# Rebalancing the norm squares between the scalar and vector engines, with reordered operand splits, table loads and first-unit matmuls

A Trainium2 kernel in raw Bass, reviewed for correctness before it was run.

## The reference

~~~python
import jax, jax.numpy as jnp
from jax import lax
import numpy as np
D_MODEL = 1024
BATCH = 1
SEQ = 256
DEPTH = 2
DEC_BATCH = 8
DEC_SEQ = 4
PAST_LEN = 2048
PAGE_SIZE = 128
CHUNK = 128
N_GROUPS_A = 8
D_A = 1024
GROUP_A = D_A // N_GROUPS_A
D_B = 1024
CONV_W = 3
D_PLE = 256
N_KEYS = 128
N_EXPERTS = N_KEYS * N_KEYS
PEER_HEADS = 8
D_QUERY = 256
D_HALF = D_QUERY // 2
TOPK = 16
PEER_BLOCK = 256
EPS = 1e-6
D_IN = 2 * D_A + 3 * D_B + 2 * D_MODEL
kernel_name = 'hybrid_gmlp_shortconv_peer_decoder_step'
def _rmsnorm(x, g):
    xf = x.astype(jnp.float32)
    y = xf * lax.rsqrt(jnp.mean(xf * xf, axis=-1, keepdims=True) + EPS)
    return (y * g.astype(jnp.float32)).astype(x.dtype)
def _chunk_gmlp(u, v, w_s, b_s):
    bsz, L, _ = v.shape
    n_chunks = -(-L // CHUNK)
    pad = n_chunks * CHUNK - L
    vp = jnp.pad(v, ((0, 0), (0, pad), (0, 0)))
    vc = vp.reshape(bsz, n_chunks, CHUNK, N_GROUPS_A, GROUP_A)
    mask = jnp.tril(jnp.ones((CHUNK, CHUNK), dtype=bool))
    w = jnp.where(mask[None], w_s, jnp.zeros_like(w_s))
    s = jnp.einsum('gts,bcsgd->bctgd', w, vc) + b_s.T[None, None, :, :, None]
    s = s.reshape(bsz, n_chunks * CHUNK, D_A)[:, :L]
    return u * s
def _short_conv(xc, prev, conv_w):
    L = xc.shape[1]
    xp = jnp.concatenate([prev.astype(xc.dtype), xc], axis=1)
    y = conv_w[0] * xp[:, :L] + conv_w[1] * xp[:, 1:L + 1] + conv_w[2] * xp[:, 2:]
    return y, xp[:, L:]
def _peer(h, w_q, k1, k2, u_tab, v_tab):
    bsz, L, d = h.shape
    T = bsz * L
    nb = -(-T // PEER_BLOCK)
    hf = jnp.pad(h.reshape(T, d), ((0, nb * PEER_BLOCK - T), (0, 0)))
    hb = hf.reshape(nb, PEER_BLOCK, d)
    def block_fn(xb):
        q = (xb @ w_q).reshape(PEER_BLOCK, PEER_HEADS, D_QUERY)
        s1 = jnp.einsum('thd,kd->thk', q[..., :D_HALF], k1).astype(jnp.float32)
        s2 = jnp.einsum('thd,kd->thk', q[..., D_HALF:], k2).astype(jnp.float32)
        t1, i1 = lax.top_k(s1, TOPK)
        t2, i2 = lax.top_k(s2, TOPK)
        cand = (t1[..., :, None] + t2[..., None, :]).reshape(PEER_BLOCK, PEER_HEADS, TOPK * TOPK)
        ts, ic = lax.top_k(cand, TOPK)
        e1 = jnp.take_along_axis(i1, ic // TOPK, axis=-1)
        e2 = jnp.take_along_axis(i2, ic % TOPK, axis=-1)
        eid = e1 * N_KEYS + e2
        g = jax.nn.softmax(ts, axis=-1)
        ue = u_tab[eid]
        a = jax.nn.gelu(jnp.einsum('thkd,td->thk', ue, xb).astype(jnp.float32))
        ve = v_tab[eid]
        return jnp.einsum('thk,thkd->td', (g * a).astype(xb.dtype), ve)
    out = lax.map(block_fn, hb).reshape(nb * PEER_BLOCK, d)[:T]
    return out.reshape(bsz, L, d)
def _layer(x, pe, conv_prev, ln1, w_in, ln_v, w_s, b_s, conv_w, w_a, w_b, w_o,
           ln2, w_q, k1, k2, u_tab, v_tab, ln3, w_pg, w_ple):
    h = _rmsnorm(x, ln1)
    z = h @ w_in
    idx = [D_A, 2 * D_A, 2 * D_A + D_B, 2 * D_A + 2 * D_B, 2 * D_A + 3 * D_B,
           2 * D_A + 3 * D_B + D_MODEL]
    u, v, bg, cg, xin, ga, gb = jnp.split(z, idx, axis=-1)
    u = jax.nn.gelu(u)
    v = _rmsnorm(jax.nn.gelu(v), ln_v)
    ya = _chunk_gmlp(u, v, w_s, b_s) @ w_a
    yc, conv_new = _short_conv(cg * xin, conv_prev, conv_w)
    yb = (bg * yc) @ w_b
    x = x + (jax.nn.sigmoid(ga) * ya + jax.nn.sigmoid(gb) * yb) @ w_o
    x = x + _peer(_rmsnorm(x, ln2), w_q, k1, k2, u_tab, v_tab)
    x = x + jax.nn.sigmoid(_rmsnorm(x, ln3) @ w_pg) * (pe @ w_ple)
    return x, v, conv_new
def setup_inputs(seed: int = 0) -> dict:
    key = jax.random.key(seed)
    ks = jax.random.split(key, 32)
    f32 = jnp.float32
    nrm = lambda k, s, sc: (jax.random.normal(k, s, f32) * sc).astype(f32)
    gain = lambda k, s: 1.0 + 0.02 * jax.random.normal(k, s, f32)
    return {
        'x_prompt': nrm(ks[0], (BATCH, SEQ, D_MODEL), 1.0),
        'x_sample': nrm(ks[1], (DEC_BATCH, DEC_SEQ, D_MODEL), 1.0),
        'state_conv': nrm(ks[2], (DEPTH, DEC_BATCH, CONV_W - 1, D_B), 1.0),
        'p_prompt': nrm(ks[3], (DEPTH, BATCH, SEQ, D_PLE), 1.0),
        'p_sample': nrm(ks[4], (DEPTH, DEC_BATCH, DEC_SEQ, D_PLE), 1.0),
        'ln1': gain(ks[5], (DEPTH, D_MODEL)),
        'w_in': nrm(ks[6], (DEPTH, D_MODEL, D_IN), D_MODEL ** -0.5),
        'ln_v': gain(ks[7], (DEPTH, D_A)),
        'w_s': nrm(ks[8], (DEPTH, N_GROUPS_A, CHUNK, CHUNK), CHUNK ** -0.5),
        'b_s': gain(ks[9], (DEPTH, N_GROUPS_A, CHUNK)),
        'conv_w': nrm(ks[10], (DEPTH, CONV_W, D_B), CONV_W ** -0.5),
        'w_a': nrm(ks[11], (DEPTH, D_A, D_MODEL), D_A ** -0.5),
        'w_b': nrm(ks[12], (DEPTH, D_B, D_MODEL), D_B ** -0.5),
        'w_o': nrm(ks[13], (DEPTH, D_MODEL, D_MODEL), D_MODEL ** -0.5),
        'ln2': gain(ks[14], (DEPTH, D_MODEL)),
        'w_q': nrm(ks[15], (DEPTH, D_MODEL, PEER_HEADS * D_QUERY), D_MODEL ** -0.5),
        'k1': nrm(ks[16], (DEPTH, N_KEYS, D_HALF), D_HALF ** -0.5),
        'k2': nrm(ks[17], (DEPTH, N_KEYS, D_HALF), D_HALF ** -0.5),
        'u_tab': nrm(ks[18], (DEPTH, N_EXPERTS, D_MODEL), D_MODEL ** -0.5),
        'v_tab': nrm(ks[19], (DEPTH, N_EXPERTS, D_MODEL), PEER_HEADS ** -0.5),
        'ln3': gain(ks[20], (DEPTH, D_MODEL)),
        'w_pg': nrm(ks[21], (DEPTH, D_MODEL, D_MODEL), D_MODEL ** -0.5),
        'w_ple': nrm(ks[22], (DEPTH, D_PLE, D_MODEL), D_PLE ** -0.5),
        'ln_f': gain(ks[23], (D_MODEL,)),
    }
def reference(x_prompt, x_sample, state_conv, p_prompt, p_sample, ln1, w_in, ln_v,
              w_s, b_s, conv_w, w_a, w_b, w_o, ln2, w_q, k1, k2, u_tab, v_tab,
              ln3, w_pg, w_ple, ln_f):
    conv_p0 = jnp.zeros((x_prompt.shape[0], CONV_W - 1, D_B), x_prompt.dtype)
    xp, xs = x_prompt, x_sample
    conv_prompt, conv_sample, v_sample = [], [], []
    for i in range(DEPTH):
        lp = (ln1[i], w_in[i], ln_v[i], w_s[i], b_s[i], conv_w[i], w_a[i], w_b[i], w_o[i],
              ln2[i], w_q[i], k1[i], k2[i], u_tab[i], v_tab[i], ln3[i], w_pg[i], w_ple[i])
        xp, _, cp = _layer(xp, p_prompt[i], conv_p0, *lp)
        xs, vs, cs = _layer(xs, p_sample[i], state_conv[i], *lp)
        conv_prompt.append(cp)
        conv_sample.append(cs)
        v_sample.append(vs)
    y_prompt = _rmsnorm(xp, ln_f)
    y_sample = _rmsnorm(xs, ln_f)
    return (y_prompt, y_sample, jnp.stack(conv_prompt), jnp.stack(conv_sample), jnp.stack(v_sample))
_drawn_inputs = setup_inputs
def setup_inputs(seed=0):
    import zlib
    import numpy as np
    out = dict(_drawn_inputs(seed))
    spreads = {}
    factors = {'ln3': 19.532, 'ln_f': 8.435}
    for name, (base, spread) in spreads.items():
        noise = np.random.default_rng([zlib.crc32(name.encode()), seed]).standard_normal(out[name].shape)
        drawn = base * np.exp(spread * noise) if base else spread * noise
        out[name] = __import__('jax').numpy.asarray(drawn.astype(out[name].dtype))
    for name, factor in factors.items():
        out[name] = (out[name] * factor).astype(out[name].dtype)
    return out
~~~

## The kernel before

This version passed the check below.

Parts that the change does not touch are left out, as marked.

~~~python
import concourse.bass as bass
from concourse import mybir
from contextlib import ExitStack
P = 128
DEPTH = 2
D = 1024
C = D // P
SEQ, DEC_B, DEC_S = 256, 8, 4
DEC = DEC_B * DEC_S
T = SEQ + DEC
CHUNK = 128
GROUPS = 8
HEADS = 8
KEYS = 128
TOPK = 16
D_PLE = 256
CP = D_PLE // P
EPS = 1e-6
TILES = SEQ // P
PER_BLOCK = P // DEC
S_BLOCKS = HEADS // PER_BLOCK
BLOCKS = S_BLOCKS + TILES * HEADS
PAIRS = BLOCKS // 2
PICKS = S_BLOCKS * TOPK
RING = 3
N_EXPERTS = KEYS * KEYS
W_SCALE = 32768.0
W_TINY = 2.0 ** -24
EXT = 2 + SEQ + DEC_B * (2 + DEC_S)
SEGS = ["v", "u", "c", "x", "b", "ga", "gb"]
Q_A = 14
Q_B = 16
Q_O = 18
Q_Q = 20
Q_U = 24
Q_V = Q_U + KEYS // 4
Q_PLE = Q_V + KEYS // 4
Q_PG = Q_PLE + 1
QUADS = Q_PG + 2
UNITS = 4 * QUADS
U_MIX = 16
GROUP = 4
N_GROUPS = SEQ // GROUP
PER_QUAD = N_GROUPS // U_MIX
U_ONLY = 3
U_TOP = KEYS // 4 - U_ONLY - U_MIX
N_FINE = 4 * (U_TOP + U_ONLY)
LOWS = KEYS + 1
E_MIX = 4 * (U_TOP + U_ONLY)
EVACS = UNITS - KEYS - 2 * 4
NORMS = 4
SQUARES = 4 * C
V_BANK = [0, 1, 2, 3, 5, 6, 7, 4]
OUT_BANK = [4, 5, 6, 7, 2, 3, 4, 5]
PLE_BANK = [0, 0, 6, 2]
GATE_BANK = [0, 1, 2, 3, 5, 6, 7, 3]
PREPS = 8 * C + CP
T_OPS = 4 * C
HALF = KEYS // 8
X_UNITS = C * T // SEQ
X_UPS = 2 * C
# ... lines 62 to 65 left out
ALU = mybir.AluOpType
ACT = mybir.ActivationFunctionType
AX = mybir.AxisListType
LOWEST = -3.0e38
def hybrid_trunk(nc, stream, u_rows, x_in, pe_in, conv_in, gains_in, ws_in, ws_blk_in, bias_in, keys_in,
                 y_out, conv_out, v_out):
    ctx = ExitStack()
    with ctx:
        def sb(name, shape, dt, where=ctx):
            return where.enter_context(nc.sbuf_tensor(name, shape, dt))
        def sem(name):
            return ctx.enter_context(nc.semaphore(name))
# ... lines 78 to 149 left out
        ps = ctx.enter_context(nc.psum_tensor("ps", [P, 8, 512], F32))
# ... lines 151 to 160 left out
        x_keep = nc.dram_tensor("x_keep", (P, C * T), F32, kind="Internal").ap()
# ... lines 162 to 192 left out
        plus = sem("plus")
        scaled = sem("scaled")
        sig = sem("sig")
        tr_ok = sem("tr_ok")
        tok_ok = sem("tok_ok")
        s_ok = sem("s_ok")
        s_used = sem("s_used")
        s_sum = sem("s_sum")
        part_hi = sem("part_hi")
        x_up = sem("x_up")
        cx_ok = sem("cx_ok")
        after_ok = sem("after_ok")
        tap_ok = [sem(f"tap_ok{k}") for k in range(3)]
        sc_ok = sem("sc_ok")
        sc_in = sem("sc_in")
        top_ok = sem("top_ok")
        ex_ok = sem("ex_ok")
        rt_w = sem("rt_w")
        rT_ok = sem("rT_ok")
# ... lines 212 to 267 left out
        def _(pool):
# ... lines 269 to 282 left out
            for L in range(DEPTH):
# ... lines 284 to 344 left out
                with pool.Fori(0, U_TOP + U_ONLY) as i:
                    for j in range(4):
                        pool.wait_ge(hi_half, L * N_FINE + i * 4 + (j + 1))
                        lower((j + 2) % 4, 0, D // 2).then_inc(lo_half, 1)
                        pool.wait_ge(hi, L * UNITS + i * 4 + (4 * Q_U + j + 3))
                        lower((j + 2) % 4, D // 2, D).then_inc(lo, 1)
                def gather(k):
                    table, at = (u_rows, 0) if k < PICKS else (v_rows, 1)
# ... lines 353 to 362 left out
                def lower_unit(q, j):
                    pool.wait_ge(hi, L * UNITS + q * 4 + (j + 3))
                    lower((j + 2) % 4, 0, D // 2).then_inc(lo_half, 1)
                    lower((j + 2) % 4, D // 2, D).then_inc(lo, 1)
                with pool.Fori(Q_V - U_MIX, Q_V - 1) as q:
                    for j in range(4):
                        lower_unit(q, j)
                for j in range(3):
                    lower_unit(Q_V - 1, j)
                pool.wait_ge(evac, L * EVACS + (4 + 4 * Q_V))
                pool.sem_inc(passed, 1)
                pool.dma_start(pe_op[:, :, :], pe_in[bass.ds(L, 1)].rearrange("o p c t -> (o p) c t")
                               ).then_inc(pe_got, 16)
                for k in range(RING - 1, 2 * PICKS):
                    gather(k)
                    if k == PICKS:
                        pool.wait_ge(m_lo, L * KEYS + X_UNITS)
                        pool.sem_inc(passed, 1)
                        pool.dma_start(flat(x[:, :, :]), x_keep).then_inc(back, 16)
                pool.drain()
                sum_chunks(L * SQUARES + 3 * C, direct=2)
            pool.wait_ge(out_v, 16 * DEPTH)
            pool.wait_ge(out_c, 16 * DEPTH)
            pool.wait_ge(kept, 16 * DEPTH)
            pool.wait_ge(out_y, 16 * C // 2)
        @block.scalar
        def _(act):
            for _ in range(4):
                act.nop().then_inc(evac, 1)
            act.wait_ge(const_dve, 3)
            def squares(c):
                act.activation(sq[:, c, :], x[:, c, :], ACT.Square).then_inc(sq_ok, 1)
            act.activation(spare[:, :], eps[:, :], ACT.Copy)
            act.wait_ge(raw_in[0], 16)
            act.activation(w_hi[:, 0, :], raw[:, 0, :], ACT.Copy).then_inc(hi, 1)
            act.wait_ge(gains_got, 16)
            for c in range(C):
                act.wait_ge(x_got[c // 2], 16)
                act.activation(h_hi[:, c, :], x[:, c, :], ACT.Copy, scale=gains[:, 0, 0, c:c + 1]).then_inc(op_hi, 1)
            act.wait_ge(raw_in[1], 16)
            act.activation(w_hi[:, 1, :], raw[:, 1, :], ACT.Copy).then_inc(hi, 1)
            for c in range(C):
                squares(c)
            for L in range(DEPTH):
                q0 = L * QUADS
                u0 = L * UNITS
                def split(q, j):
                    act.wait_ge(raw_in[j], (q0 + q) * 16 + 16)
                    act.activation(w_hi[:, j % 2, :], raw[:, j, :], ACT.Copy).then_inc(hi, 1)
                def split_ple(j):
                    act.wait_ge(raw_in[j], (q0 + Q_PLE) * 16 + 16)
                    act.activation(w_hi[:, j % 2, 0:D // 2], raw[:, j, 0:D // 2], ACT.Copy).then_inc(hi, 1)
                def segment(q_first, quads, evacuate):
                    with act.Fori(0, quads) as i:
                        for j in range(4):
                            act.wait_ge(mm, u0 + i * 4 + (4 * q_first + j + 1))
                            evacuate(i, j).then_inc(evac, 1)
                            split(i + (q_first + (j + 2) // 4), (j + 2) % 4)
                def fine_segment(first, quads, beside=None):
                    with act.Fori(first, first + quads) as i:
                        for j in range(4):
                            k = (j + 2) % 4
                            act.wait_ge(mm_half, L * N_FINE + i * 4 + (j + 1))
                            act.wait_ge(raw_in[k], (q0 + i) * 16 + (16 * (Q_U + (j + 2) // 4) + 16))
                            act.activation(w_hi[:, k % 2, 0:D // 2], raw[:, k, 0:D // 2], ACT.Copy
                                           ).then_inc(hi_half, 1)
                            act.wait_ge(mm, u0 + i * 4 + (4 * Q_U + j + 1))
                            act.activation(w_hi[:, k % 2, D // 2:D], raw[:, k, D // 2:D], ACT.Copy
                                           ).then_inc(hi, 1)
                            act.activation(unit_ap(mat, i * 4 + j), ps[:, j, 0:SEQ], ACT.Gelu_apprx_tanh
                                           ).then_inc(evac, 1)
                            if beside is not None:
                                beside(i * 4 + j, j)
                def bring_table(func):
                    act.activation(spare[:, :], eps[:, :], func)
                def mean_root(n):
                    bring_table(ACT.Sqrt)
                    act.wait_ge(ss_ok, L * NORMS + n)
                    act.activation(root[:, :], ps[:, 4, 0:T], ACT.Sqrt, bias=eps[:, 0:1],
                                   scale=1.0 / D).then_inc(rt_ok, 1)
                def upper(dst, src, scale=1.0):
                    act.activation(dst, src, ACT.Copy, scale=scale).then_inc(op_hi, 1)
                def gain(kind, c):
                    return gains[:, :, :, :].rearrange("p l k c -> p (l k c)")[:, bass.ds(L * (8 * C) + kind * C + c, 1)]
                def emptied(n):
                    act.wait_ge(evac, L * EVACS + (n + 5))
                def to_z(first, func):
                    def evacuate(i, j):
                        return act.activation(unit_ap(z, i * 4 + (first + j)), ps[:, j, 0:T], func)
                    return evacuate
                def step(q, j):
                    act.wait_ge(mm, u0 + q * 4 + (j + 1))
                    split(q + (j + 2) // 4, (j + 2) % 4)
                def gelu(n):
                    emptied(n)
                    return act.activation(unit_ap(z, n), unit_ap(z, n), ACT.Gelu_apprx_tanh)
# ... lines 459 to 461 left out
                for n in range(3, 8):
                    step(n // 4, n % 4)
                    gelu(n - 3)
                for n in range(5, 8):
                    gelu(n)
                act.drain()
                with act.Fori(0, 2) as i:
                    for j in range(4):
                        step(i + 2, j)
                        gelu(i * 4 + (8 + j))
                        act.wait_ge(t_ok, L * T_OPS + i * 4 + (j + 1))
                        upper(unit_ap(b_hi, i * 4 + j), unit_ap(t_op, i * 4 + j))
                        act.activation(unit_ap(sq, i * 4 + j), unit_ap(z, i * 4 + j), ACT.Square).then_inc(sq_ok, 1)
                step(4, 0)
                step(4, 1)
                mean_root(2)
                for j in range(4):
                    if j >= 2:
                        step(4, j)
                    act.activation(z[:, 16 + j, :], ps[:, j, 0:T], ACT.Copy).then_inc(evac, 1)
                segment(5, 1, to_z(20, ACT.Copy))
                def to_rows(k):
# ... lines 484 to 504 left out
                for u in range(8):
                    act.wait_ge(mm, u0 + (4 * 8 + u + 1))
                    act.activation(z[:, 32 + u, :], ps[:, u % 4, 0:T], ACT.Copy).then_inc(evac, 1)
                    split(8 + (u + 2) // 4, (u + 2) % 4)
                    if u >= 1:
                        mixed(u - 1)
                bring_table(ACT.Sigmoid)
                for u in range(8):
                    act.wait_ge(mm, u0 + (4 * 10 + u + 1))
                    act.activation(z[:, 40 + u, :], ps[:, u % 4, 0:T], ACT.Sigmoid).then_inc(evac, 1)
                    split(10 + (u + 2) // 4, (u + 2) % 4)
                    if u == 0:
# ... lines 517 to 523 left out
                        step(i + Q_A, j)
                        act.wait_ge(conv_ok, L * C + i * 4 + (j + 1))
                        upper(unit_ap(b_hi, i * 4 + j), unit_ap(z, i * 4 + (32 + j)))
                with act.Fori(0, 2) as i:
                    for j in range(4):
                        step(i + Q_B, j)
                        act.wait_ge(t_ok, L * T_OPS + i * 4 + (2 * C + j + 1))
                        upper(unit_ap(h_hi, i * 4 + j), unit_ap(t_op, i * 4 + j))
                for c in range(C):
                    step(Q_O + c // 4, c % 4)
                    emptied(4 * Q_O + c)
                    upper(b_hi[:, c, :], x[:, c, :], gain(2, c))
                    squares(c)
                step(Q_Q, 0)
                step(Q_Q, 1)
                mean_root(3)
                step(Q_Q, 2)
                step(Q_Q, 3)
                with act.Fori(0, 2) as i:
                    for j in range(4):
                        step(i + (Q_Q + 1), j)
                        act.wait_ge(t_ok, L * T_OPS + i * 4 + (3 * C + j + 1))
# ... lines 546 to 561 left out
                act.wait_ge(kept, L * 16 + 16)
                bring_table(ACT.Gelu_apprx_tanh)
                def one_tiles(e, n):
                    return act.activation(mat[:, bass.ds(e, n), :].rearrange("p o t -> p (o t)"),
                                          ones[:, 0:1].to_broadcast([P, n * SEQ]), ACT.Copy)
                fine_segment(0, 1)
                fine_segment(1, U_TOP - 1, lambda u, j: one_tiles(u + (KEYS - 4 * U_TOP), 1))
                act.wait_ge(top_ok, L + 1)
                act.activation(route[:, 2, :, :], route[:, 2, :, :], ACT.Exp).then_inc(ex_ok, 1)
                bring_table(ACT.Gelu_apprx_tanh)
                fine_segment(U_TOP, U_ONLY - 1)
                act.wait_ge(rT_ok, L + 1)
                act.sem_inc(passed, 1)
                below = (KEYS - 4 * (U_TOP - 1) - E_MIX) // 4
                def low_halves(g, b, of):
                    act.wait_ge(hot_up, L * N_GROUPS + g + 1)
                    for t in of:
                        act.activation(hots[b][:, 2, t, :], hots[b][:, 0, t, :], ACT.Copy,
                                       scale=routeT[:, 3, bass.ds(g * GROUP + t, 1)]).then_inc(hot_low, 1)
                def mixing_gelu(j):
                    act.activation(ps[:, j, 0:SEQ], ps[:, j, 0:SEQ], ACT.Gelu_apprx_tanh).then_inc(au_ok, 1)
                def mat_upper(e, j):
                    act.activation(h_hi[:, j, 0:SEQ], unit_ap(mat, e), ACT.Copy).then_inc(m_hi, 1)
                def rest_of_ones(u, j):
                    if j == 2:
# ... lines 587 to 603 left out
                act.sem_inc(passed, 1)
                act.activation(m_first[:, 0, :], mat[:, 0, :], ACT.Copy).then_inc(m_hi, 1)
                act.wait_ge(mm, u0 + 4 * Q_V)
                mixing_gelu(3)
                mat_upper(1, 1)
# ... lines 609 to 651 left out
                def gained(c):
                    act.wait_ge(x_up, L * X_UPS + (C + c + 1))
                    upper(b_hi[:, c, :], x[:, c, :], gain(3, c))
                def keep_ple(j):
                    for k in range(2):
                        a = act.activation(z[:, 2 * j + k, :], ps[:, PLE_BANK[j] + k, 0:T], ACT.Copy)
                    a.then_inc(evac, 1)
                def gate_upper(j):
                    act.wait_ge(raw_in[j], (q0 + Q_PG) * 16 + 16)
                    act.activation(w_hi[:, j, D // 2:D], raw[:, j, D // 2:D], ACT.Copy).then_inc(part_hi, 1)
                def gate_rest(j):
                    unit_done(Q_PLE, j + 2)
                    act.activation(w_hi[:, j, 0:D // 2], raw[:, j, 0:D // 2], ACT.Copy).then_inc(hi, 1)
                unit_done(Q_PLE, 0)
                split_ple(2)
# ... lines 667 to 673 left out
                gained(4)
                gained(5)
                gate_rest(0)
                gained(6)
                gained(7)
                gate_upper(1)
                keep_ple(2)
                gate_rest(1)
                keep_ple(3)
                for c in range(C):
                    squares(c)
                def sigmoid(c):
                    act.wait_ge(scaled, L * C + (c + 1))
                    act.activation(ps[:, GATE_BANK[c], 0:T], ps[:, GATE_BANK[c], 0:T], ACT.Sigmoid).then_inc(sig, 1)
                def next_operand(c):
                    act.wait_ge(x_up, L * X_UPS + (2 * C + c + 1))
                    if L < DEPTH - 1:
                        upper(h_hi[:, c, :], x[:, c, :], gain(7, c))
                    squares(c)
                step(Q_PG, 0)
                step(Q_PG, 1)
# ... lines 695 to 703 left out
                sigmoid(3)
                sigmoid(4)
                next_operand(2)
                for c in range(5, C):
                    if c == 5 or L < DEPTH - 1:
                        step(Q_PG + 1, c - 4)
                    sigmoid(c)
                    next_operand(c - 2)
                next_operand(C - 2)
                next_operand(C - 1)
            act.activation(spare[:, :], eps[:, :], ACT.Sqrt)
            act.wait_ge(ss_ok, DEPTH * NORMS + 1)
            act.activation(root[:, :], ps[:, 4, 0:T], ACT.Sqrt, bias=eps[:, 0:1], scale=1.0 / D).then_inc(rt_ok, 1)
        @block.vector
        def _(dve):
            dve.memset(ones[:, :], 1.0).then_inc(const_dve, 1)
            dve.memset(ident[:, :], 1.0).then_inc(const_dve, 1)
            dve.memset(eps[:, :], EPS).then_inc(const_dve, 1)
            for _ in range(2):
# ... lines 723 to 725 left out
            def first_lower(j):
                dve.wait_ge(hi, j + 1)
                dve.tensor_tensor(w_lo[:, j, :], raw[:, j, :], w_hi[:, j, :].bitcast(F32),
                                  ALU.subtract).then_inc(lo, 1)
            first_lower(0)
            for c in range(C):
# ... lines 732 to 745 left out
            for L in range(DEPTH):
                u0 = L * UNITS
                def split(q, j):
                    dve.wait_ge(hi, u0 + q * 4 + (j + 1))
                    dve.tensor_tensor(w_lo[:, j % 2, :], raw[:, j, :], w_hi[:, j % 2, :].bitcast(F32),
                                      ALU.subtract).then_inc(lo, 1)
                def ahead(q, j):
                    split(q + (j + 2) // 4, (j + 2) % 4)
# ... lines 754 to 760 left out
                def evacuated(quads):
                    dve.wait_ge(evac, L * EVACS + (4 + 4 * quads))
                def inverse_root(n):
                    dve.wait_ge(rt_ok, L * NORMS + n)
                    dve.reciprocal(root[:, :], root[:, :])
                    dve.drain()
                def normalised(kind, c, src):
                    dve.scalar_tensor_tensor(out=unit_ap(t_op, c), in0=unit_ap(src, c), scalar=gain(kind, c),
                                             in1=root[:, :], op0=ALU.mult, op1=ALU.mult).then_inc(t_ok, 1)
                def lower(n, c, hi_of, lo_of, src):
                    dve.wait_ge(op_hi, L * PREPS + n + 1)
# ... lines 772 to 778 left out
                def evacuate(q, j, dst, factor):
                    dve.wait_ge(mm, u0 + q * 4 + (j + 1))
                    dve.tensor_tensor(dst, ps[:, j, 0:T], factor, ALU.mult).then_inc(evac, 1)
                def first_v(n):
                    dve.wait_ge(mm, u0 + (n + 1))
                    dve.tensor_tensor(z[:, n, :], ps[:, V_BANK[n], 0:T], root[:, :], ALU.mult).then_inc(evac, 1)
                for n in range(3):
                    ahead(0, n)
                inverse_root(1)
                first_v(0)
                ahead(0, 3)
                first_v(1)
                first_v(2)
                ahead(1, 0)
                first_v(3)
                first_v(4)
                for n in range(5, 8):
                    ahead(1, n - 4)
                    first_v(n)
                with dve.Fori(0, 2) as i:
                    for j in range(4):
                        evacuate(i + 2, j, unit_ap(z, i * 4 + (8 + j)), root[:, :])
                        normalised(0, i * 4 + j, x)
                        ahead(i + 2, j)
                        lower(i * 4 + (C + j), i * 4 + j, b_hi, b_lo, t_op)
                ahead(4, 0)
                ahead(4, 1)
                inverse_root(2)
                for n in range(2, 8):
                    ahead(4 + n // 4, n % 4)
                    if n < 6:
                        for c in (2 * n - 4, 2 * n - 3):
                            normalised(1, c, z)
                segment(6, 2)
                def biased(g):
# ... lines 814 to 816 left out
                def spatial(g):
                    dve.wait_ge(s_sum, L * GROUPS + (g + 1))
                    dve.tensor_tensor(z[:, 8 + g, :], ps[:, 4 + g % 4, 0:T], z[:, 8 + g, :],
                                      ALU.mult).then_inc(s_used, 1)
                def mixed_lower(c):
                    dve.wait_ge(op_hi, L * PREPS + (2 * C + c + 1))
                    dve.tensor_tensor(h_lo[:, c, :], z[:, 8 + c, :], h_hi[:, c, :].bitcast(F32),
                                      ALU.subtract).then_inc(op_lo, 1)
                def tap(k, c):
                    dve.wait_ge(tap_ok[k - 1], L * C + (c + 1))
                    dve.scalar_tensor_tensor(out=conv[:, c, 0:EXT - 2], in0=ext[:, c, k:EXT - 2 + k],
                                             scalar=taps[:, k, c:c + 1], in1=conv[:, c, 0:EXT - 2],
                                             op0=ALU.mult, op1=ALU.add).then_inc(tap_ok[k], 1)
                def conv_gate(c):
                    dve.wait_ge(tap_ok[2], L * C + (c + 1))
                    dve.tensor_tensor(z[:, 32 + c, 0:SEQ], z[:, 32 + c, 0:SEQ], conv[:, c, 0:SEQ], ALU.mult)
                    dve.tensor_tensor(sample(z[:, 32:40, SEQ:T])[:, c, :, :], sample(z[:, 32:40, SEQ:T])[:, c, :, :],
                                      sample(conv[:, :, 2 + SEQ:EXT])[:, c, :, 0:DEC_S], ALU.mult).then_inc(conv_ok, 1)
                dve.wait_ge(mixw_ok, L + 1)
                dve.sem_inc(passed, 1)
# ... lines 837 to 865 left out
                with dve.Fori(0, 2) as i:
                    for j in range(4):
# ... lines 868 to 870 left out
                        dve.tensor_tensor(unit_ap(b_lo, i * 4 + j), unit_ap(z, i * 4 + (32 + j)),
                                          unit_ap(b_hi, i * 4 + j).bitcast(F32), ALU.subtract).then_inc(op_lo, 1)
                dve.wait_ge(out_v, L * 16 + 16)
                dve.sem_inc(passed, 1)
                with dve.Fori(0, 2) as i:
                    for j in range(4):
                        evacuate(i + Q_B, j, unit_ap(t_op, i * 4 + j), unit_ap(z, i * 4 + (48 + j)))
                        dve.wait_ge(evac, L * EVACS + i * 4 + (4 * Q_B + j + 5))
                        dve.tensor_tensor(unit_ap(t_op, i * 4 + j), unit_ap(t_op, i * 4 + j),
                                          unit_ap(z, i * 4 + (40 + j)), ALU.add).then_inc(t_ok, 1)
                        ahead(i + Q_B, j)
                        lower(i * 4 + (4 * C + j), i * 4 + j, h_hi, h_lo, t_op)
                for c in range(C):
                    dve.wait_ge(mm, u0 + (4 * Q_O + c + 1))
                    dve.tensor_tensor(x[:, c, :], x[:, c, :], ps[:, c % 4, 0:T], ALU.add).then_inc(evac, 1)
                    ahead(Q_O + c // 4, c % 4)
                    lower_scaled(5 * C + c, c, 2, b_hi, b_lo)
                ahead(Q_Q, 0)
                ahead(Q_Q, 1)
                inverse_root(3)
                evacuate(Q_Q, 0, z[:, 0, :], root[:, :])
                ahead(Q_Q, 2)
                evacuate(Q_Q, 1, z[:, 1, :], root[:, :])
                evacuate(Q_Q, 2, z[:, 2, :], root[:, :])
                evacuate(Q_Q, 3, z[:, 3, :], root[:, :])
                ahead(Q_Q, 3)
                with dve.Fori(0, 2) as i:
# ... lines 898 to 1117 left out
                ahead_ple(0)
                dve.wait_ge(mm, u0 + 4 * Q_PLE)
                dve.sem_inc(passed, 1)
                dve.tensor_scalar(v_sum[:, 1, 512:1024], ps[:, 7, :], 1.0 / W_SCALE, None, ALU.mult).then_inc(sum_dve, 1)
                ahead_ple(1)
                dve.wait_ge(back, L * 16 + 16)
# ... lines 1124 to 1135 left out
                def gate_lower(j):
                    dve.wait_ge(part_hi, L * 2 + (j + 1))
                    dve.tensor_tensor(w_lo[:, j, D // 2:D], raw[:, j, D // 2:D],
                                      w_hi[:, j, D // 2:D].bitcast(F32), ALU.subtract)
                    dve.wait_ge(hi, u0 + (4 * Q_PG + j + 1))
                    dve.tensor_tensor(w_lo[:, j, 0:D // 2], raw[:, j, 0:D // 2],
                                      w_hi[:, j, 0:D // 2].bitcast(F32), ALU.subtract).then_inc(lo, 1)
                ahead_ple(3)
                add_experts(6)
                add_experts(7)
                ple_lower(4)
                gate_lower(0)
                ple_lower(5)
                ple_lower(6)
                ple_lower(7)
                gate_lower(1)
                def scale(c):
                    dve.wait_ge(mm, u0 + (Q_PG * 4 + c + 1))
                    dve.tensor_tensor(ps[:, GATE_BANK[c], 0:T], ps[:, GATE_BANK[c], 0:T], root[:, :], ALU.mult).then_inc(scaled, 1)
                def gate(c):
                    dve.wait_ge(sig, L * C + (c + 1))
                    dve.tensor_tensor(ps[:, GATE_BANK[c], 0:T], ps[:, GATE_BANK[c], 0:T], z[:, c, :], ALU.mult).then_inc(plus, 1)
                def add_gated(c):
                    dve.wait_ge(plus, L * C + (c + 1))
                    dve.tensor_tensor(x[:, c, :], x[:, c, :], ps[:, GATE_BANK[c], 0:T], ALU.add).then_inc(x_up, 1)
                def next_lower(c):
                    if L < DEPTH - 1:
# ... lines 1163 to 1189 left out
                gate(C - 2)
                add_gated(C - 2)
                if L < DEPTH - 1:
                    ahead(Q_PG + 1, 3)
                gate(C - 1)
                add_gated(C - 1)
                next_lower(C - 3)
                next_lower(C - 2)
                next_lower(C - 1)
            dve.wait_ge(rt_ok, DEPTH * NORMS + 1)
            dve.reciprocal(root[:, :], root[:, :])
            dve.drain()
            for c in range(C):
                dve.scalar_tensor_tensor(out=t_op[:, c, :], in0=x[:, c, :], scalar=gains[:, DEPTH - 1, 7, c:c + 1],
                                         in1=root[:, :], op0=ALU.mult, op1=ALU.mult).then_inc(t_ok, 1)
        @block.tensor
        def _(pe):
            pe.wait_ge(const_dve, 3)
            pe.wait_ge(const_pool, 2)
            def sum_squares(n, direct=0):
                pe.wait_ge(sum_ok, n)
                m = pe.matmul(ps[:, 4, 0:T], ones[:, :], sq[:, 0, :], start=True, stop=(direct == 0))
                if direct:
                    pe.wait_ge(sq_ok, n * C)
                for c in range(C - direct, C):
                    m = pe.matmul(ps[:, 4, 0:T], ones[:, :], sq[:, c, :], start=False, stop=(c == C - 1))
                m.then_inc(ss_ok, 1)
            for L in range(DEPTH):
                u0 = L * UNITS
                e0 = L * EVACS
                def product(out, j, col, rhs_hi, rhs_lo, first, last):
                    wh = w_hi[:, j % 2, col:col + P]
                    wl = w_lo[:, j % 2, col:col + P]
                    pe.matmul(out, wh, rhs_hi, start=first, stop=False)
                    pe.matmul(out, wh, rhs_lo, start=False, stop=False)
                    return pe.matmul(out, wl, rhs_hi, start=False, stop=last)
                def unit(q, j, evac_q, a_hi, a_lo):
                    pe.wait_ge(lo, u0 + q * 4 + (j + 1))
                    pe.wait_ge(evac, e0 + evac_q * 4 + (j + 1))
                    for c in range(C):
                        m = product(ps[:, j, 0:T], j, c * P, a_hi[:, c, :], a_lo[:, c, :], c == 0, c == C - 1)
                    m.then_inc(mm, 1)
                def segment(q_first, quads, a_hi=h_hi, a_lo=h_lo, skipped=0):
                    pe.sem_inc(passed, 1)
                    with pe.Fori(0, quads) as i:
                        for j in range(4):
                            unit(i + q_first, j, i + (q_first - skipped), a_hi, a_lo)
                def operand(n):
                    pe.wait_ge(op_lo, L * PREPS + n)
                def first_quad(q, n, skipped=0, a_hi=h_hi, a_lo=h_lo, squares=None,
                               order=range(C), until=(0, 0, 0, 0), squares_at=1, direct=0, after=0):
                    for j in range(after, 4):
                        if until[j]:
                            pe.wait_ge(evac, e0 + ((q - skipped) * 4 + until[j]))
                        pe.wait_ge(lo, u0 + (q * 4 + j + 1))
                        if q == 0:
                            pe.wait_ge(x_up, L * X_UPS + (j + 1 if j < 3 else C))
                        else:
                            pe.wait_ge(evac, e0 + ((q - skipped) * 4 + j + 1))
                        for k, c in enumerate(order):
                            if j == 0:
                                operand(n + k + 1)
                            m = product(ps[:, j, 0:T], j, c * P, a_hi[:, c, :], a_lo[:, c, :], k == 0, k == C - 1)
                        m.then_inc(mm, 1)
                        if j == squares_at and squares is not None:
                            sum_squares(L * NORMS + squares, direct)
                def unit_pair():
                    for chunks in (range(5), range(5, C)):
                        for j in range(2):
                            pe.wait_ge(lo, u0 + (j + 1))
                            pe.wait_ge(x_up, L * X_UPS + (j + 1))
                            for c in chunks:
                                if j == 0:
                                    operand(c + 1)
                                m = product(ps[:, j, 0:T], j, c * P, h_hi[:, c, :], h_lo[:, c, :], c == 0, c == C - 1)
                            if chunks[-1] == C - 1:
                                m.then_inc(mm, 1)
                if L:
                    unit_pair()
                first_quad(0, 0, squares=1, squares_at=2, after=2 if L else 0)
                for j in range(4):
                    pe.wait_ge(lo, u0 + (4 + j + 1))
                    if j == 3:
                        pe.wait_ge(evac, e0 + 5)
                    for c in range(C):
                        m = product(ps[:, V_BANK[4 + j], 0:T], j, c * P, h_hi[:, c, :], h_lo[:, c, :],
                                    c == 0, c == C - 1)
                    m.then_inc(mm, 1)
                segment(2, 2)
                first_quad(4, C, a_hi=b_hi, a_lo=b_lo, squares=2)
# ... lines 1280 to 1420 left out
                def ple_unit(j):
                    pe.wait_ge(lo, u0 + (4 * Q_PLE + j + 1))
                    for k in range(2):
                        for c in range(CP):
                            m = product(ps[:, PLE_BANK[j] + k, 0:T], j, (k * CP + c) * P,
                                        h_hi[:, 4 + c, :], h_lo[:, 4 + c, :], c == 0, c == CP - 1)
                    m.then_inc(mm, 1)
                def ple_kept(j):
                    pe.wait_ge(evac, e0 + (4 * (Q_PLE - KEYS // 4) + j + 5))
                def turn(c):
                    out = ps[:, OUT_BANK[c], :]
# ... lines 1432 to 1443 left out
                ple_kept(0)
                ple_unit(1)
                for c in (6, 7):
                    pe.wait_ge(x_up, L * X_UPS + (C + c - 5))
                    turn(c)
                pe.wait_ge(x_up, L * X_UPS + (C + 4))
                ple_unit(2)
                pe.wait_ge(x_up, L * X_UPS + (C + 6))
                ple_unit(3)
                first_quad(Q_PG, 7 * C + CP, skipped=KEYS // 4, a_hi=b_hi, a_lo=b_lo, squares=4, until=(2, 0, 4, 0), direct=2)
                for j in range(4):
                    pe.wait_ge(lo, u0 + (4 * (Q_PG + 1) + j + 1))
                    if j == 0:
                        pe.wait_ge(x_up, L * X_UPS + 2 * C)
                    if j == 3:
                        pe.wait_ge(x_up, L * X_UPS + (2 * C + 4))
                    for c in range(C):
                        m = product(ps[:, GATE_BANK[4 + j], 0:T], j, c * P, b_hi[:, c, :], b_lo[:, c, :], c == 0, c == C - 1)
                    m.then_inc(mm, 1)
            for c in range(C):
                pe.wait_ge(sq_ok, DEPTH * SQUARES + c + 1)
                m = pe.matmul(ps[:, 4, 0:T], ones[:, :], sq[:, c, :], start=(c == 0), stop=(c == C - 1))
            m.then_inc(ss_ok, 1)
def kernel(x_prompt, x_sample, state_conv, p_prompt, p_sample, ln1, w_in, ln_v, w_s, b_s, conv_w, w_a, w_b,
           w_o, ln2, w_q, k1, k2, u_tab, v_tab, ln3, w_pg, w_ple, ln_f):
    import numpy as np
    import concourse.bacc as bacc
    from concourse.bass_utils import run_bass_kernel_spmd
    def lay(a):
        return np.ascontiguousarray(np.asarray(a))
# ... lines 1474 to 1526 left out
    ins = [nc.dram_tensor(n, a.shape, F32, kind="ExternalInput").ap() for n, a in arrays.items()]
    shapes = {"y_out": (P, C, T), "conv_out": (DEPTH, P, C, 2 + 2 * DEC_B),
              "v_out": (DEPTH, P, C, DEC)}
    outs = [nc.dram_tensor(n, sh, F32, kind="ExternalOutput").ap() for n, sh in shapes.items()]
# ... lines 1531 to 1539 left out
~~~

## The change

The change shortens waits around the norms and the quad boundaries. Half of the squares for the fourth norm of the layer, and the last square of the final norm, move from the scalar engine to the vector engine under the new semaphores `sq_dve` and `sq_last`, and the Pool engine sums only four chunks. Operand splits on the critical path are issued ahead of weight splits, a Gelu table load is tucked behind a half-unit copy, and the tensor engine interleaves the first two units of the second layer differently. The running total of `sq_ok` is kept at `SQUARES` per layer so that later waits keep their numbers.

~~~diff
--- before.py
+++ after.py
@@ -198,8 +198,10 @@
         s_ok = sem("s_ok")
         s_used = sem("s_used")
         s_sum = sem("s_sum")
         part_hi = sem("part_hi")
+        sq_dve = sem("sq_dve")
+        sq_last = sem("sq_last")
         x_up = sem("x_up")
         cx_ok = sem("cx_ok")
         after_ok = sem("after_ok")
         tap_ok = [sem(f"tap_ok{k}") for k in range(3)]
@@ -379,9 +381,9 @@
                         pool.wait_ge(m_lo, L * KEYS + X_UNITS)
                         pool.sem_inc(passed, 1)
                         pool.dma_start(flat(x[:, :, :]), x_keep).then_inc(back, 16)
                 pool.drain()
-                sum_chunks(L * SQUARES + 3 * C, direct=2)
+                sum_chunks(L * SQUARES + 3 * C, direct=C // 2)
             pool.wait_ge(out_v, 16 * DEPTH)
             pool.wait_ge(out_c, 16 * DEPTH)
             pool.wait_ge(kept, 16 * DEPTH)
             pool.wait_ge(out_y, 16 * C // 2)
@@ -417,23 +419,27 @@
                         for j in range(4):
                             act.wait_ge(mm, u0 + i * 4 + (4 * q_first + j + 1))
                             evacuate(i, j).then_inc(evac, 1)
                             split(i + (q_first + (j + 2) // 4), (j + 2) % 4)
+                def fine_quad(i, beside=None, back_to=None):
+                    for j in range(4):
+                        k = (j + 2) % 4
+                        act.wait_ge(mm_half, L * N_FINE + i * 4 + (j + 1))
+                        act.wait_ge(raw_in[k], (q0 + i) * 16 + (16 * (Q_U + (j + 2) // 4) + 16))
+                        act.activation(w_hi[:, k % 2, 0:D // 2], raw[:, k, 0:D // 2], ACT.Copy
+                                       ).then_inc(hi_half, 1)
+                        if j == 0 and back_to is not None:
+                            bring_table(back_to)
+                        act.wait_ge(mm, u0 + i * 4 + (4 * Q_U + j + 1))
+                        act.activation(w_hi[:, k % 2, D // 2:D], raw[:, k, D // 2:D], ACT.Copy
+                                       ).then_inc(hi, 1)
+                        act.activation(unit_ap(mat, i * 4 + j), ps[:, j, 0:SEQ], ACT.Gelu_apprx_tanh
+                                       ).then_inc(evac, 1)
+                        if beside is not None:
+                            beside(i * 4 + j, j)
                 def fine_segment(first, quads, beside=None):
                     with act.Fori(first, first + quads) as i:
-                        for j in range(4):
-                            k = (j + 2) % 4
-                            act.wait_ge(mm_half, L * N_FINE + i * 4 + (j + 1))
-                            act.wait_ge(raw_in[k], (q0 + i) * 16 + (16 * (Q_U + (j + 2) // 4) + 16))
-                            act.activation(w_hi[:, k % 2, 0:D // 2], raw[:, k, 0:D // 2], ACT.Copy
-                                           ).then_inc(hi_half, 1)
-                            act.wait_ge(mm, u0 + i * 4 + (4 * Q_U + j + 1))
-                            act.activation(w_hi[:, k % 2, D // 2:D], raw[:, k, D // 2:D], ACT.Copy
-                                           ).then_inc(hi, 1)
-                            act.activation(unit_ap(mat, i * 4 + j), ps[:, j, 0:SEQ], ACT.Gelu_apprx_tanh
-                                           ).then_inc(evac, 1)
-                            if beside is not None:
-                                beside(i * 4 + j, j)
+                        fine_quad(i, beside)
                 def bring_table(func):
                     act.activation(spare[:, :], eps[:, :], func)
                 def mean_root(n):
                     bring_table(ACT.Sqrt)
@@ -467,11 +473,11 @@
                 act.drain()
                 with act.Fori(0, 2) as i:
                     for j in range(4):
                         step(i + 2, j)
-                        gelu(i * 4 + (8 + j))
                         act.wait_ge(t_ok, L * T_OPS + i * 4 + (j + 1))
                         upper(unit_ap(b_hi, i * 4 + j), unit_ap(t_op, i * 4 + j))
+                        gelu(i * 4 + (8 + j))
                         act.activation(unit_ap(sq, i * 4 + j), unit_ap(z, i * 4 + j), ACT.Square).then_inc(sq_ok, 1)
                 step(4, 0)
                 step(4, 1)
                 mean_root(2)
@@ -529,11 +535,14 @@
                         step(i + Q_B, j)
                         act.wait_ge(t_ok, L * T_OPS + i * 4 + (2 * C + j + 1))
                         upper(unit_ap(h_hi, i * 4 + j), unit_ap(t_op, i * 4 + j))
                 for c in range(C):
-                    step(Q_O + c // 4, c % 4)
+                    if c < C - 1:
+                        step(Q_O + c // 4, c % 4)
                     emptied(4 * Q_O + c)
                     upper(b_hi[:, c, :], x[:, c, :], gain(2, c))
+                    if c == C - 1:
+                        step(Q_O + c // 4, c % 4)
                     squares(c)
                 step(Q_Q, 0)
                 step(Q_Q, 1)
                 mean_root(3)
@@ -567,10 +576,10 @@
                 fine_segment(0, 1)
                 fine_segment(1, U_TOP - 1, lambda u, j: one_tiles(u + (KEYS - 4 * U_TOP), 1))
                 act.wait_ge(top_ok, L + 1)
                 act.activation(route[:, 2, :, :], route[:, 2, :, :], ACT.Exp).then_inc(ex_ok, 1)
-                bring_table(ACT.Gelu_apprx_tanh)
-                fine_segment(U_TOP, U_ONLY - 1)
+                fine_quad(U_TOP, back_to=ACT.Gelu_apprx_tanh)
+                fine_segment(U_TOP + 1, U_ONLY - 2)
                 act.wait_ge(rT_ok, L + 1)
                 act.sem_inc(passed, 1)
                 below = (KEYS - 4 * (U_TOP - 1) - E_MIX) // 4
                 def low_halves(g, b, of):
@@ -679,10 +688,11 @@
                 gate_upper(1)
                 keep_ple(2)
                 gate_rest(1)
                 keep_ple(3)
-                for c in range(C):
+                for c in range(C // 2):
                     squares(c)
+                act.sem_inc(sq_ok, C // 2)
                 def sigmoid(c):
                     act.wait_ge(scaled, L * C + (c + 1))
                     act.activation(ps[:, GATE_BANK[c], 0:T], ps[:, GATE_BANK[c], 0:T], ACT.Sigmoid).then_inc(sig, 1)
                 def next_operand(c):
@@ -709,9 +719,10 @@
                         step(Q_PG + 1, c - 4)
                     sigmoid(c)
                     next_operand(c - 2)
                 next_operand(C - 2)
-                next_operand(C - 1)
+                if L < DEPTH - 1:
+                    next_operand(C - 1)
             act.activation(spare[:, :], eps[:, :], ACT.Sqrt)
             act.wait_ge(ss_ok, DEPTH * NORMS + 1)
             act.activation(root[:, :], ps[:, 4, 0:T], ACT.Sqrt, bias=eps[:, 0:1], scale=1.0 / D).then_inc(rt_ok, 1)
         @block.vector
@@ -794,14 +805,16 @@
                 first_v(4)
                 for n in range(5, 8):
                     ahead(1, n - 4)
                     first_v(n)
-                with dve.Fori(0, 2) as i:
+                for i in range(2):
                     for j in range(4):
                         evacuate(i + 2, j, unit_ap(z, i * 4 + (8 + j)), root[:, :])
                         normalised(0, i * 4 + j, x)
-                        ahead(i + 2, j)
+                        if i * 4 + j < C - 1:
+                            ahead(i + 2, j)
                         lower(i * 4 + (C + j), i * 4 + j, b_hi, b_lo, t_op)
+                ahead(3, 3)
                 ahead(4, 0)
                 ahead(4, 1)
                 inverse_root(2)
                 for n in range(2, 8):
@@ -882,10 +895,12 @@
                         lower(i * 4 + (4 * C + j), i * 4 + j, h_hi, h_lo, t_op)
                 for c in range(C):
                     dve.wait_ge(mm, u0 + (4 * Q_O + c + 1))
                     dve.tensor_tensor(x[:, c, :], x[:, c, :], ps[:, c % 4, 0:T], ALU.add).then_inc(evac, 1)
-                    ahead(Q_O + c // 4, c % 4)
+                    if c < C - 1:
+                        ahead(Q_O + c // 4, c % 4)
                     lower_scaled(5 * C + c, c, 2, b_hi, b_lo)
+                ahead(Q_O + 1, 3)
                 ahead(Q_Q, 0)
                 ahead(Q_Q, 1)
                 inverse_root(3)
                 evacuate(Q_Q, 0, z[:, 0, :], root[:, :])
@@ -1148,8 +1163,11 @@
                 ple_lower(5)
                 ple_lower(6)
                 ple_lower(7)
                 gate_lower(1)
+                dve.wait_ge(x_up, L * X_UPS + 2 * C)
+                for c in range(C // 2, C):
+                    dve.tensor_tensor(sq[:, c, :], x[:, c, :], x[:, c, :], ALU.mult).then_inc(sq_dve, 1)
                 def scale(c):
                     dve.wait_ge(mm, u0 + (Q_PG * 4 + c + 1))
                     dve.tensor_tensor(ps[:, GATE_BANK[c], 0:T], ps[:, GATE_BANK[c], 0:T], root[:, :], ALU.mult).then_inc(scaled, 1)
                 def gate(c):
@@ -1195,8 +1213,10 @@
                 add_gated(C - 1)
                 next_lower(C - 3)
                 next_lower(C - 2)
                 next_lower(C - 1)
+            dve.wait_ge(x_up, DEPTH * X_UPS + C)
+            dve.tensor_tensor(sq[:, C - 1, :], x[:, C - 1, :], x[:, C - 1, :], ALU.mult).then_inc(sq_last, 1)
             dve.wait_ge(rt_ok, DEPTH * NORMS + 1)
             dve.reciprocal(root[:, :], root[:, :])
             dve.drain()
             for c in range(C):
@@ -1209,9 +1229,9 @@
             def sum_squares(n, direct=0):
                 pe.wait_ge(sum_ok, n)
                 m = pe.matmul(ps[:, 4, 0:T], ones[:, :], sq[:, 0, :], start=True, stop=(direct == 0))
                 if direct:
-                    pe.wait_ge(sq_ok, n * C)
+                    pe.wait_ge(sq_dve, direct * ((n + NORMS - 1) // NORMS))
                 for c in range(C - direct, C):
                     m = pe.matmul(ps[:, 4, 0:T], ones[:, :], sq[:, c, :], start=False, stop=(c == C - 1))
                 m.then_inc(ss_ok, 1)
             for L in range(DEPTH):
@@ -1253,18 +1273,17 @@
                         m.then_inc(mm, 1)
                         if j == squares_at and squares is not None:
                             sum_squares(L * NORMS + squares, direct)
                 def unit_pair():
-                    for chunks in (range(5), range(5, C)):
-                        for j in range(2):
-                            pe.wait_ge(lo, u0 + (j + 1))
-                            pe.wait_ge(x_up, L * X_UPS + (j + 1))
-                            for c in chunks:
-                                if j == 0:
-                                    operand(c + 1)
-                                m = product(ps[:, j, 0:T], j, c * P, h_hi[:, c, :], h_lo[:, c, :], c == 0, c == C - 1)
-                            if chunks[-1] == C - 1:
-                                m.then_inc(mm, 1)
+                    for j, chunks in ((0, range(5)), (1, range(3)), (0, range(5, C)), (1, range(3, C))):
+                        pe.wait_ge(lo, u0 + (j + 1))
+                        pe.wait_ge(x_up, L * X_UPS + (j + 1))
+                        for c in chunks:
+                            if j == 0:
+                                operand(c + 1)
+                            m = product(ps[:, j, 0:T], j, c * P, h_hi[:, c, :], h_lo[:, c, :], c == 0, c == C - 1)
+                        if chunks[-1] == C - 1:
+                            m.then_inc(mm, 1)
                 if L:
                     unit_pair()
                 first_quad(0, 0, squares=1, squares_at=2, after=2 if L else 0)
                 for j in range(4):
@@ -1449,9 +1468,9 @@
                 pe.wait_ge(x_up, L * X_UPS + (C + 4))
                 ple_unit(2)
                 pe.wait_ge(x_up, L * X_UPS + (C + 6))
                 ple_unit(3)
-                first_quad(Q_PG, 7 * C + CP, skipped=KEYS // 4, a_hi=b_hi, a_lo=b_lo, squares=4, until=(2, 0, 4, 0), direct=2)
+                first_quad(Q_PG, 7 * C + CP, skipped=KEYS // 4, a_hi=b_hi, a_lo=b_lo, squares=4, until=(2, 0, 4, 0), direct=C // 2)
                 for j in range(4):
                     pe.wait_ge(lo, u0 + (4 * (Q_PG + 1) + j + 1))
                     if j == 0:
                         pe.wait_ge(x_up, L * X_UPS + 2 * C)
@@ -1460,9 +1479,12 @@
                     for c in range(C):
                         m = product(ps[:, GATE_BANK[4 + j], 0:T], j, c * P, b_hi[:, c, :], b_lo[:, c, :], c == 0, c == C - 1)
                     m.then_inc(mm, 1)
             for c in range(C):
-                pe.wait_ge(sq_ok, DEPTH * SQUARES + c + 1)
+                if c < C - 1:
+                    pe.wait_ge(sq_ok, DEPTH * SQUARES + c + 1)
+                else:
+                    pe.wait_ge(sq_last, 1)
                 m = pe.matmul(ps[:, 4, 0:T], ones[:, :], sq[:, c, :], start=(c == 0), stop=(c == C - 1))
             m.then_inc(ss_ok, 1)
 def kernel(x_prompt, x_sample, state_conv, p_prompt, p_sample, ln1, w_in, ln_v, w_s, b_s, conv_w, w_a, w_b,
            w_o, ln2, w_q, k1, k2, u_tab, v_tab, ln3, w_pg, w_ple, ln_f):
~~~

## The check

The check is the build for the chip, then a run in the instruction-level simulator with its race detector on. The run must end, and the outputs must be finite and agree with the reference within bounds. The ways it can end:

A. it passes
B. a data race: two accesses to the same memory (SBUF, PSUM or DRAM) that nothing orders, a PSUM bank conflict among them
C. a semaphore race: a wait that different increments can meet, or an increment or clear that is not ordered with a wait and can change what the wait sees
D. deadlock or hang: instructions wait on each other for ever, whether the build finds the cycle, the simulator stops, or the run times out
E. NaN or inf turns up in an output or on the way
F. wrong values: finite, but they differ from the reference by more than the check allows
G. a read of memory that was never written or still holds another tile's data, or an access out of bounds
H. the build refuses the kernel: no space, an operand or instruction that the hardware rules do not allow, or a check of the builder such as low-precision accumulation
I. the chip stops the program with an error

## The review, before the run

**Least trusted: `act.sem_inc(sq_ok, C // 2)`.** It directly follows `for c in range(C // 2): squares(c)`. Each square raises `sq_ok` by 1 when it completes. The bare `sem_inc` is attached to no activation.

The Trainium skill's PSUM page says semaphore operations run on the sequencer, which waits only for earlier instructions to be dispatched. The four squares fit in ScalarE's 8-deep queue, so the +4 can land while they are still queued.

Pool's `sum_chunks(L * SQUARES + 3 * C, direct=C // 2)` takes chunks 0 to 3. Its body is not shown, but its base argument implies waits between 25 and 28 in layer 0 and between 57 and 60 in layer 1. Before this point `sq_ok` is 24 or 56, so an early +4 alone reaches 28 or 60. Every such wait can then be met either by the squares or by the `sem_inc`.

Nothing orders the two: there is no `act.drain()` and no wait by ACT on `sq_ok`. Pool could add `sq[:, 0..3]` before ACT has written them. This kernel does not treat program order as completion elsewhere, since it drains after `dve.reciprocal` and before the ACT loop that squares `z`. The existing `sem_inc(passed, 1)` uses shown carry no data, so they set no precedent.

**`sq_ok` totals.** Norms 1 to 3 give 24, then 4 + 4 makes 32. `next_operand` adds 8 in layer 0. Layer 1 ends at 64, then gets 7 more, and the last PE loop waits for 65 to 71. The totals balance; only the order is wrong.

**`sq_dve`.** DVE adds 4 per layer. PE waits `direct * ((n + NORMS - 1) // NORMS)`: n=4 gives 4 and n=8 gives 8. Safe.

**`sq[:, 4..7]` reuse.** Norm 3's Pool reads precede `sum_ok`, PE, `ss_ok`, ACT's root, `rt_ok` and `inverse_root(3)` on DVE, so the new DVE writes follow them. ACT's later squares follow PE's read, provided that the hidden norm-4 root waits on `ss_ok` as the others do.

**`x_up`.** The waits imply an initial 8 and 16 more per layer. `L * X_UPS + 2 * C` is all of `add_experts`, and `DEPTH * X_UPS + C` = 40 is the last `add_gated`. DVE's reads of `x` are covered.

**`sq_last`.** There is one increment and one wait. Its write to `sq[:, 7]` follows layer 1's norm-4 root. ACT skips `next_operand(C - 1)` only in the last layer.

**Deadlock in quads 2–3.** `lower` for chunk 7 now precedes `ahead(3, 3)`. It needs ACT's `upper`, which needs `t_ok` from the earlier `normalised`. ACT's `step(3, 3)` needs `mm` 16, which DVE has already awaited. There is no cycle. Moving `gelu` after `upper` keeps its `emptied` wait, and the squares there read `z` 0 to 7, drained before the loop.

**Deadlock at `Q_O`.** For c=7, ACT's `upper` waits only for DVE's add. `step` then produces `hi` for the delayed `ahead(Q_O + 1, 3)`. There is no cycle, and the `hi`, `lo` and `op_hi` counts are unchanged.

**`fine_quad`.** Quad 13 is straight-line and quad 14 is one loop trip, the same two quads as before. Increments match, and the Gelu table is brought in before quad 13's first Gelu.

**`unit_pair`.** Chunks run 0–4, 0–2, 5–7, 3–7 over banks 0 and 1. Each bank starts once at c=0 and stops once at c=7. Unit 0 still raises `mm` first. Unit 1's operands were awaited by unit 0's passes.

**Build and numerics.** Shapes agree and two semaphores are added. fp32 multiplication in place of `Square` is within tolerance.

The likely report is a semaphore race on `sq_ok`. A data race on `sq` is the second form of the same fault. It passes only if the simulator retires `sem_inc` after the preceding activations and the detector treats that as order.

Chances: A 0.32, B 0.14, C 0.45, D 0.03, E 0.01, F 0.03, G 0.01, H 0.01, I 0.00

Forecast: C

## The result

The version read memory that it had not written, or went out of bounds.

~~~text
RuntimeError: Attempt to read data for sbuf tensor ext (id: 29) accessed memory that's potentially conflicting with
  - mat (line 75, 
~~~

## The repair

A later version passed the same check. Against the failing version:

~~~diff
--- before.py
+++ after.py
@@ -683,21 +683,21 @@
                 gained(4)
                 gained(5)
                 gate_rest(0)
                 gained(6)
                 gained(7)
                 gate_upper(1)
                 keep_ple(2)
                 gate_rest(1)
                 keep_ple(3)
-                for c in range(C // 2):
+                for c in range(C // 2 - 1):
                     squares(c)
-                act.sem_inc(sq_ok, C // 2)
+                act.activation(sq[:, C // 2 - 1, :], x[:, C // 2 - 1, :], ACT.Square).then_inc(sq_ok, 1 + C // 2)
                 def sigmoid(c):
                     act.wait_ge(scaled, L * C + (c + 1))
                     act.activation(ps[:, GATE_BANK[c], 0:T], ps[:, GATE_BANK[c], 0:T], ACT.Sigmoid).then_inc(sig, 1)
                 def next_operand(c):
                     act.wait_ge(x_up, L * X_UPS + (2 * C + c + 1))
                     if L < DEPTH - 1:
                         upper(h_hi[:, c, :], x[:, c, :], gain(7, c))
                     squares(c)
                 step(Q_PG, 0)
~~~

## Why

**The fault.** The cause is the bare increment after the shortened loop of squares:

`for c in range(C // 2): squares(c)`
`act.sem_inc(sq_ok, C // 2)`

Each `squares(c)` raises `sq_ok` when its activation completes. The `sem_inc` is attached to no activation. The Trainium skill's PSUM page says that a sequencer-only increment follows the dispatch of earlier instructions, not their completion.

**The arithmetic.** `C` is 8, so the squares of the first three norms leave `sq_ok` at 24 in layer 0. In layer 1 the same point starts from 32 + 24 = 56. Four squares and a bare +4 then follow.

ScalarE's queue holds eight instructions, so the +4 can land while the squares are still in it. The count is then 28 or 60 with none of the four completed. Pool's `sum_chunks(L * SQUARES + 3 * C, direct=C // 2)` is based on 24 or 56. Its body is left out, but if it waits for its four chunks at base + 1 to base + 4, the bare +4 alone meets every wait. Pool is then released without being ordered behind ScalarE's completed work.

**From there to the message.** The tool names neither `sq` nor `sq_ok`, but `sq` is a view of `ext` (`sq = ext[:, :, 0:T]`, in the lines left out). It refuses a read of `ext` because the bytes may belong to `mat`. So the two tensors share SBUF bytes.

In each layer, code order puts the convolution's use of `ext` (`tap`, `in0=ext[:, c, k:EXT - 2 + k]`) before the expert phase that fills `mat` (`fine_quad`, `one_tiles`). The handover back, from `mat` to `ext`, is made in the same layer by the squares of its fourth norm. Pool's `sum_chunks` is its last step in the layer body before layer 1. Pool's wait on `sq_ok`, which is not printed, is the link by which its reads of `sq` are ordered after ScalarE's squares. An increment that does not stand for completion weakens that link. The word "potentially" fits a check on ownership.

**What is not settled.** The message is cut off and does not name the reading instruction, its engine or its layer. The convolution's writers of `ext` and the placement of both tensors are left out.

**The repair.** It has one hunk. The loop now issues three squares, and the fourth is written out with `.then_inc(sq_ok, 1 + C // 2)`. The count goes 24, 25, 26, 27, then 32, and the last five arrive only when the fourth square has completed. ScalarE is strict FIFO, so the first three are done by then. Any wait for 28 to 32 now stands for completed squares, and the layer total stays `SQUARES`.

This is a cure of the ordering, not a silencing. It adds no exemption, and it ties the credit to the producing instruction. Nothing else in the repair changed, so the other edits of the change passed the check as they stood: `sq_dve`, `sq_last`, `fine_quad`, the moved `ahead` and `step` calls, and `unit_pair`.

## On a chip

The bare increment can do harm on a chip: if Pool's hidden waits are as supposed above, Pool may add `sq[:, 0..3]` before ScalarE has written them, which would give a wrong fourth norm of the layer (`squares=4`) without an error. This rests on the Trainium skill's PSUM page, which says a trailing sequencer increment is not a completion signal, and on the code.

## The review in hindsight

The review named the cause. It put `act.sem_inc(sq_ok, C // 2)` first, gave the right reason ("The bare `sem_inc` is attached to no activation"), and counted 24 to 28 and 56 to 60. The only hunk of the repair replaces that line. It chose letter C, with 0.01 on G, so the forecast missed the form of the failure.

The step that went wrong was "The likely report is a semaphore race on `sq_ok`. A data race on `sq` is the second form of the same fault." It did not ask what the bytes of `sq`, a view of `ext`, hold before the squares write them. The `where=` argument of `sb` hints that tensors may live in separate contexts and share bytes. That `ext` and `mat` do so is settled only in lines left out, and is no fault of the review.

## What to carry to other kernels

When work moves off an engine and a count has to be topped up to keep its total, put the extra increment on the last producing instruction of an engine that completes its work in order, not on a bare `sem_inc` with no covering wait or drain ahead of it. The increment of 5 on one activation was built and simulated here, not run on a chip. Balanced totals do not show that a count stands for finished work. A weakened wait can be reported at a tensor that the changed lines do not name, so in a kernel whose tensors share memory, ask what the bytes read behind that wait held before.
